# A change to a kernel

A Trainium2 kernel in raw Bass for eight cores. Each change is traced through the code before it is run; then its result is given, and at the end why.

## The inputs

From the reference program:

~~~python
D_MODEL = 1024
BATCH = 8
SEQ = 2048
DEPTH = 1
DEC_BATCH = 128
DEC_SEQ = 1
PAST_LEN = 16384
D_MIX = 2 * D_MODEL
SSD_WIDTH = (3 * D_MIX) // 4
SSD_HEAD_DIM = 64
SSD_HEADS = SSD_WIDTH // SSD_HEAD_DIM
SSD_GROUPS = 4
SSD_HEADS_PER_GROUP = SSD_HEADS // SSD_GROUPS
SSD_STATE = 64
SSD_CONV_W = 4
SSD_CHUNK = 128
CONV_DIM = SSD_WIDTH + 2 * SSD_GROUPS * SSD_STATE
POOL_WIDTH = D_MIX - SSD_WIDTH
POOL_WINDOWS = (2, 4, 8, 16)
POOL_GROUPS = len(POOL_WINDOWS)
POOL_GROUP_DIM = POOL_WIDTH // POOL_GROUPS
POOL_MAX = max(POOL_WINDOWS)
D_FF = 128 * ((8 * D_MODEL // 3 + 127) // 128)
FFN_CONV_W = 3
IN_COLS = SSD_WIDTH + CONV_DIM + SSD_HEADS + POOL_WIDTH
EPS = 1e-6
def setup_inputs(seed: int = 0) -> dict:
    key = jax.random.key(seed)
    ks = jax.random.split(key, 24)
    f32 = jnp.float32
    L = DEPTH
    def nrm(k, shape, scale):
        return jax.random.normal(k, shape, f32) * scale
    dt0 = jnp.exp(jax.random.uniform(ks[10], (L, SSD_HEADS), f32, math.log(1e-3), math.log(1e-1)))
    return {
        "x_prompt": nrm(ks[0], (BATCH, SEQ, D_MODEL), 1.0),
        "x_sample": nrm(ks[1], (DEC_BATCH, DEC_SEQ, D_MODEL), 1.0),
        "state_ssm": nrm(ks[2], (L, DEC_BATCH, SSD_HEADS, SSD_HEAD_DIM, SSD_STATE), 0.1),
        "state_conv": nrm(ks[3], (L, DEC_BATCH, SSD_CONV_W - 1, CONV_DIM), 1.0),
        "state_pool": nrm(ks[4], (L, DEC_BATCH, POOL_MAX - 1, POOL_WIDTH), 1.0),
        "state_ffn_conv": nrm(ks[5], (L, DEC_BATCH, FFN_CONV_W - 1, 2 * D_FF), 1.0),
        "norm1_w": 1.0 + nrm(ks[6], (L, D_MODEL), 0.02),
        "w_in": nrm(ks[7], (L, D_MODEL, IN_COLS), D_MODEL ** -0.5),
        "conv_w": nrm(ks[8], (L, SSD_CONV_W, CONV_DIM), SSD_CONV_W ** -0.5),
        "conv_b": nrm(ks[9], (L, CONV_DIM), 0.02),
        "dt_bias": dt0 + jnp.log(-jnp.expm1(-dt0)),
        "a_log": jnp.log(jax.random.uniform(ks[11], (L, SSD_HEADS), f32, 1.0, 16.0)),
        "d_skip": 1.0 + nrm(ks[12], (L, SSD_HEADS), 0.1),
        "ssd_norm_w": 1.0 + nrm(ks[13], (L, SSD_WIDTH), 0.02),
        "pool_w": nrm(ks[14], (L, POOL_GROUPS, POOL_GROUP_DIM, POOL_GROUP_DIM), POOL_GROUP_DIM ** -0.5),
        "pool_scale": 1.0 + nrm(ks[15], (L, POOL_WIDTH), 0.1),
        "w_out": nrm(ks[16], (L, D_MIX, D_MODEL), D_MIX ** -0.5),
        "norm2_w": 1.0 + nrm(ks[17], (L, D_MODEL), 0.02),
        "w_up": nrm(ks[18], (L, D_MODEL, 2 * D_FF), D_MODEL ** -0.5),
        "ffn_conv_w": nrm(ks[19], (L, FFN_CONV_W, 2 * D_FF), FFN_CONV_W ** -0.5),
        "ffn_conv_b": nrm(ks[20], (L, 2 * D_FF), 0.02),
        "w_down": nrm(ks[21], (L, D_FF, D_MODEL), D_FF ** -0.5),
        "final_norm_w": 1.0 + nrm(ks[22], (D_MODEL,), 0.02),
    }
~~~

## The kernel

This version passes the check below. Parts that the changes do not touch are left out, as marked.

~~~python
import contextlib
import numpy as np
import concourse.bass as bass
import concourse.mybir as mybir
from concourse.bass_utils import run_bass_kernel_spmd
F32 = mybir.dt.float32
BF16 = mybir.dt.bfloat16
AF = mybir.ActivationFunctionType
ALU = mybir.AluOpType
AX = mybir.AxisListType
NCORES = 8
D = 1024
SEQ = 2048
# ... lines 14 to 22 left out
INC = 4120
# ... lines 24 to 35 left out
    def did(self, *event):
        self.count += self.step
        self.table[event] = self.count
        return self.sem, self.step
    def after(self, *event):
        return self.sem, self.table.get(event, 1)
# ... lines 42 to 45 left out
def build_pass(table):
# ... lines 47 to 49 left out
    EI, EO = "ExternalInput", "ExternalOutput"
    x_p = dram("x_p", [SEQ, D], EI)
    x_s = dram("x_s", [NS, D], EI)
# ... lines 53 to 56 left out
    norm1_w = dram("norm1_w", [D // 128, 128], EI)
    w_in = dram("w_in", [D, INC], EI)
# ... lines 59 to 66 left out
    w_out = dram("w_out", [2 * D, D], EI)
    norm2_w = dram("norm2_w", [D // 128, 128], EI)
    w_up = dram("w_up", [D, 2 * DFF], EI)
    ffn_conv_w = dram("ffn_conv_w", [3 * 44, 128], EI)
    ffn_conv_b = dram("ffn_conv_b", [44, 128], EI)
    w_down = dram("w_down", [DFF, D], EI)
    final_norm_w = dram("final_norm_w", [1, D], EI)
    y_p = dram("y_p", [SEQ, D], EO)
    y_s = dram("y_s", [NS, D], EO)
# ... lines 76 to 83 left out
    x2s = dram("x2s", [SEQ + NS, D], "Internal")
# ... lines 85 to 94 left out
    def sb(stack, name, shape, dt=F32):
        return stack.enter_context(nc.sbuf_tensor(name, list(shape), dt))
# ... lines 97 to 103 left out
    vecA = sb(st, "vecA", [128, 112])
# ... lines 105 to 123 left out
    const_dve = signal("const_dve")
# ... lines 125 to 131 left out
    w_out_in = signal("w_out_in", 16)
    smp_pe = signal("smp_pe")
    smp_act = signal("smp_act")
    smp_dve = signal("smp_dve")
# ... lines 136 to 150 left out
    end_act = signal("end_act")
# ... lines 152 to 184 left out
    xin_ld = signal("xin_ld", 16)
# ... lines 186 to 217 left out
    ws = st.enter_context(contextlib.ExitStack())
    WA = sb(st, "WA", [128, 8 * INC + 16 * D], BF16)
# ... lines 220 to 224 left out
    up_block = {cc: b for b, (lo, hi) in enumerate(UPB) for cc in range(lo, hi)}
# ... lines 226 to 241 left out
    w_x_sb = WA[:, 0:8 * XW].rearrange("p (k c) -> p k c", k=8)
    w_z_sb = WA[:, 8 * XW:8 * INC].rearrange("p (k c) -> p k c", k=8)
    w_out_sb = WA[:, 8 * INC:8 * INC + 16 * D].rearrange("p (k c) -> p k c", k=16)
    pw16 = sb(ws, "pw16", [128, 4, 128], BF16)
    junk = sb(ws, "junk", [128, D], BF16)
    ssq = sb(ws, "ssq", [128, 8])
    ssq4 = sb(ws, "ssq4", [128, 4])
    Hs4 = sb(ws, "Hs4", [128, 4, 256])
    Hs = [Hs4[:, i, :].rearrange("p (a n) -> p a n", a=4) for i in range(2)]
    Tb = Hs4[:, 2, :].rearrange("p (a n) -> p a n", a=4)
    Pb = Hs4[:, 3, :].rearrange("p (a n) -> p a n", a=4)
    dtx_r = sb(ws, "dtx_r", [128, 3, P])
    y_r = sb(ws, "y_r", [128, 3, P])
    dec_r = sb(ws, "dec_r", [128, 3])
    B_r = sb(ws, "B_r", [128, NST])
# ... lines 257 to 262 stand in the diff
    hnTs = sb(sst, "hnTs", [128, 8, NS], BF16)
    dt_s = sb(sst, "dt_s", [NS, H])
    zs = sb(sst, "zs", [NS, SSDW])
    Rs = sb(sst, "Rs", [128, 16, NS])
    stc_tok = sb(sst, "stc_tok", [48, CONVD])
    stcT = sb(sst, "stcT", [128, 16, NS, 3])
    accs = sb(sst, "accs", [128, 16, NS])
    tmps = sb(sst, "tmps", [128, 16, NS])
    xa_s = sb(sst, "xa_s", [128, 16, NS])
    xbc_tok = sb(sst, "xbc_tok", [NS, CONVD])
    raw_tok = sb(sst, "raw_tok", [NS, CONVD])
    vTs = sb(sst, "vTs", [128, 4, NS])
    v_tok = sb(sst, "v_tok", [NS, POOLW])
    stp_tok = [sb(sst, f"stp_tok{i}", [120, POOLW]) for i in range(2)]
    stpT = sb(sst, "stpT", [128, 4, NS, 15])
# ... lines 278 to 288 left out
    vec_pieces = [
        (vecA[:, 0:112], [(norm1_w, 8), (norm2_w, 8), (conv_w, 64), (conv_b, 16), (ssd_norm_w, 12), (pool_scale, 4)]),
        (vecB[:, 0:88], [(ffn_conv_w[0:88, :], 88)]),
        (vecB[:, 88:176], [(ffn_conv_w[88:132, :], 44), (ffn_conv_b, 44)]),
    ]
    with nc.Block() as block:
        @block.sync
        def _(e):
            stp_flat = st_pool.rearrange("b j c -> (b j) c")
            for i, (dst, pieces) in enumerate(vec_pieces):
                if i:
                    e.wait_ge(*vec_tr.after(i - 1))
                r0 = 0
                for src, n in pieces:
                    e.dma_start(out=stage_v[r0:r0 + n, :], in_=src).then_inc(*vec_in[i].did(r0))
# ... lines 304 to 309 stand in the diff
                    e.dma_start(out=stc_tok[:], in_=st_conv.rearrange("b k c -> (b k) c")).then_inc(*stc_ld.did())
                    for q in range(2):
                        e.dma_start(out=stp_tok[q][:], in_=stp_flat[q * 120:(q + 1) * 120, :]).then_inc(*stp_ld.did(q))
            e.wait_ge(*smp_act.after("tok_raw", 3))
            e.dma_start(out=conv_s[:, 2, :], in_=raw_tok[:]).then_inc(*smp_out.did("conv"))
            e.wait_ge(*smp_act.after("v_tok"))
            e.dma_start(out=pool_s[:, 14, :], in_=v_tok[:]).then_inc(*smp_out.did("pool"))
            e.wait_ge(*smp_dve.after("dtx"))
            e.dma_start(out=scr_dtx, in_=dtx_s[:]).then_inc(*spread_st.did("dtx"))
            e.wait_ge(*smp_act.after("dec"))
            e.dma_start(out=scr_dec, in_=dec_s).then_inc(*spread_st.did("dec"))
            for rep in range(2):
                e.dma_start(out=scr_B[:, rep::2, :],
                            in_=xbc_tok[:, 1536:1792].rearrange("p (g n) -> p g n", g=4)).then_inc(*spread_st.did("B", rep))
                e.dma_start(out=scr_C[:, rep::2, :],
# ... lines 325 to 339 left out
        def _(e):
# ... lines 341 to 345 left out
            e.wait_ge(*const_made.after("tri1"))
            e.affine_select(tri[:], tri[:], [[1, 128]], ALU.is_ge, 0.0,
                            base=0, channel_multiplier=-1).then_inc(*const_made.did("tri"))
            e.memset(ones[:], 1.0).then_inc(*const_made.did("ones"))
            e.memset(negtri[:], NEGBIG).then_inc(*const_made.did("negtri1"))
            e.wait_ge(*const_made.after("negtri1"))
            e.affine_select(negtri[:], negtri[:], [[-1, 128]], ALU.is_gt, 0.0,
                            base=0, channel_multiplier=1).then_inc(*const_made.did("negtri"))
            e.iota(invc[:], [[1, 16]], base=1, channel_multiplier=0,
                   allow_small_or_imprecise_dtypes=True).then_inc(*const_made.did("invc"))
            for kc in range(8):
                e.dma_start(out=w_x_sb[:, kc, :],
                            in_=w_in[kc * 128:(kc + 1) * 128, SSDW:INC]).then_inc(*w_xbc_in.did(kc))
            for g in range(4):
                e.dma_start(out=pw16[:, g, :], in_=pool_w[g]).then_inc(*w_pool_in.did(g))
# ... lines 361 to 369 stand in the diff
                e.activation(col, col, AF.Ln, scale=1.0 / n, bias=eps_t[0:rows, :]).then_inc(*smp_act.did(ev, "ln"))
                e.wait_ge(*smp_act.after(ev, "ln"))
                e.activation(col, col, AF.Exp, scale=-0.5).then_inc(*smp_act.did(ev, "rstd"))
            e.wait_ge(*bc_in.total())
            e.activation(a_bc[:], a_bc[:], AF.Exp).then_inc(*const_act.did("a"))
            e.wait_ge(*xs_in_ld.after("norm"))
            e.activation(junk[0:NS, :], xs_in[:], AF.Square, accum_out=ssq[0:NS, 2:3]).then_inc(*smp_act.did("sq"))
            e.wait_ge(*const_dve.after("eps"))
            e.wait_ge(*smp_act.after("sq"))
            rstd(ssq[0:NS, 2:3], D, NS, "norm")
            e.wait_ge(*smp_act.after("norm", "rstd"))
            e.activation(xs_in[:], xs_in[:], AF.Copy, scale=ssq[0:NS, 2:3]).then_inc(*smp_act.did("xn"))
            e.wait_ge(*smp_dve.after("dt_bias"))
            e.activation(dt_s[:], dt_s[:], AF.Exp).then_inc(*smp_act.did("dt_exp"))
            e.wait_ge(*smp_act.after("dt_exp"))
# ... lines 385 to 389 left out
            for which, dst in (("tok_raw", raw_tok), ("tok_xbc", xbc_tok)):
                for q in range(4):
                    e.wait_ge(*smp_pe.after(which, q))
                    e.activation(dst[:, q * 512:(q + 1) * 512], ps[0:NS, q % 2, :],
# ... lines 394 to 398 left out
            e.activation(v_tok[:], ps[0:NS, 2, :], AF.Copy).then_inc(*smp_act.did("v_tok"))
            e.dma_start(out=pool_s[:, 0:14, :], in_=st_pool[:, 1:15, :]).then_inc(*old_st.did("pool"))
            for g in range(4):
                e.wait_ge(*smp_pe.after("pool", g))
                e.activation(ycatTs[:, 12 + g, :], ps[:, 7, 64 + g * NS:64 + (g + 1) * NS], AF.Copy,
                             scale=pscale[:, g:g + 1]).then_inc(*smp_act.did("pool", g))
            e.wait_ge(*smp_dve.after("dtA"))
            e.activation(dec_s, dtA_s, AF.Exp).then_inc(*smp_act.did("dec"))
            e.wait_ge(*smp_pe.after("z", 2))
            e.activation(zs[:], ps[0:NS, 3:6, :].rearrange("p a b -> p (a b)"), AF.Silu).then_inc(*smp_act.did("zs"))
        @block.vector
        def _(e):
            e.wait_ge(*const_made.after("tri"))
            e.tensor_copy(identb[:], ident[:]).then_inc(*const_dve.did("identb"))
            e.tensor_copy(tri16[:], tri[:]).then_inc(*const_dve.did("tri16"))
# ... lines 414 to 422 stand in the diff
                e.wait_ge(*smp_pe.after("hn_tr", half))
                e.tensor_tensor(hnTs[:, half * 4:half * 4 + 4, :],
                                ps[:, half, 0:4 * NS].rearrange("p (k t) -> p k t", k=4),
                                bc(n1w[:, half * 4:half * 4 + 4].unsqueeze(2), [128, 4, NS]),
# ... lines 427 to 432 stand in the diff
                              ps[:, half, 0:384].rearrange("p (c x) -> p c x", c=8)).then_inc(*smp_dve.did("stcT", half))
            cw3 = vecA[:, 16:80].rearrange("p (k c) -> p k c", k=4)
            def bcw(k):
                return bc(cw3[:, k, :].unsqueeze(2), [128, 16, NS])
            e.wait_ge(*smp_act.after("Rs"))
            e.tensor_tensor(accs[:], Rs[:], bcw(3), ALU.mult).then_inc(*smp_dve.did("acc", 3))
            e.wait_ge(*smp_dve.after("acc", 3))
            e.tensor_tensor(accs[:], accs[:], bc(vecA[:, 80:96].unsqueeze(2), [128, 16, NS]),
                            ALU.add).then_inc(*smp_dve.did("acc_b"))
            for k in range(3):
                e.wait_ge(*(smp_dve.after("acc", k - 1) if k else smp_dve.after("acc_b")))
                e.tensor_tensor(tmps[:], stcT[:, :, :, k], bcw(k), ALU.mult).then_inc(*smp_dve.did("tap", k))
# ... lines 445 to 450 stand in the diff
                              ps[:, c % 2, 0:240]).then_inc(*smp_dve.did("stpT", c))
            e.wait_ge(*smp_act.after("vTs"))
            for g in range(4):
                w = 2 << g
                e.wait_ge(*(smp_dve.after("mTs", g - 1) if g else smp_dve.after("stpT", 3)))
                e.tensor_reduce(wsum[:], stpT[:, g, :, 15 - (w - 1):15], AX.X, ALU.add).then_inc(*smp_dve.did("wred", g))
                e.wait_ge(*smp_dve.after("wred", g))
                e.tensor_tensor(wsum[:], wsum[:], vTs[:, g, :], ALU.add).then_inc(*smp_dve.did("wsum", g))
                e.wait_ge(*smp_dve.after("wsum", g))
                e.scalar_tensor_tensor(mTs[:, g, :], wsum[:], 1.0 / w, vTs[:, g, :],
                                       ALU.mult, ALU.subtract).then_inc(*smp_dve.did("mTs", g))
            e.wait_ge(*smp_act.after("dt"))
            e.tensor_tensor(dtA_s, dt_s[:], a_bc[0:NS, :], ALU.mult).then_inc(*smp_dve.did("dtA"))
            e.wait_ge(*smp_act.after("tok_xbc", 3))
            e.tensor_tensor(dtx_s[:].rearrange("p (h d) -> p h d", h=H),
                            xbc_tok[:, 0:SSDW].rearrange("p (h d) -> p h d", h=H),
                            bc(dt_s[:].unsqueeze(2), [NS, H, P]), ALU.mult).then_inc(*smp_dve.did("dtx"))
            e.tensor_tensor(xD_s[:].rearrange("p (h d) -> p h d", h=H),
                            xbc_tok[:, 0:SSDW].rearrange("p (h d) -> p h d", h=H),
                            bc(D_bc[0:NS, :].unsqueeze(2), [NS, H, P]), ALU.mult).then_inc(*smp_dve.did("xD"))
            e.wait_ge(*spread_ld.total())
            e.tensor_tensor(bc_r[:], B_r[:], C_r[:], ALU.mult).then_inc(*smp_dve.did("bc"))
            e.wait_ge(*smp_dve.after("bc"))
            e.tensor_reduce(cb_r[:], bc_r[:], AX.X, ALU.add).then_inc(*smp_dve.did("cb_r"))
# ... lines 475 to 486 stand in the diff
                    kc = half * 4 + q
                    t = e.transpose(ps[:, half, q * NS:(q + 1) * NS], xs_in[:, kc * 128:(kc + 1) * 128], ident[0:NS, 0:NS])
                t.then_inc(*smp_pe.did("hn_tr", half))
            e.wait_ge(*smp_dve.after("hn", 1))
            e.wait_ge(*w_xbc_in.total())
            for kc in range(8):
                m = e.matmul(ps[0:NS, 2, 0:H], hnTs[:, kc, :], w_x_sb[:, kc, 2048:2072], start=kc == 0, stop=kc == 7)
            m.then_inc(*smp_pe.did("dt"))
            for c in range(16):
                col = c * 128
                for kc in range(8):
# ... lines 498 to 503 stand in the diff
                    t = e.transpose(ps[:, half, q * 48:(q + 1) * 48],
                                    stc_tok[0:48, (half * 8 + q) * 128:(half * 8 + q + 1) * 128], ident[0:48, 0:48])
                t.then_inc(*smp_pe.did("stc_tr", half))
            e.wait_ge(*smp_dve.after("stcT", 1))
            e.wait_ge(*smp_act.after("Rs"))
            for which, src in (("tok_raw", Rs), ("tok_xbc", xa_s)):
                if which == "tok_xbc":
                    e.wait_ge(*smp_act.after("xa"))
                for q4 in range(4):
                    if (which, q4) not in (("tok_raw", 0), ("tok_raw", 1)):
                        e.wait_ge(*smp_act.after("tok_raw" if which == "tok_raw" or q4 < 2 else "tok_xbc", (q4 - 2) % 4))
# ... lines 515 to 520 stand in the diff
                for kc in range(8):
                    m = e.matmul(ps[:, 7, c * NS:(c + 1) * NS], w_x_sb[:, kc, col:col + 128], hnTs[:, kc, :],
                                 start=kc == 0, stop=kc == 7)
            m.then_inc(*smp_pe.did("v"))
            e.wait_ge(*smp_act.after("vTs"))
            for q in range(4):
                t = e.transpose(ps[0:NS, 2, q * 128:(q + 1) * 128], vTs[:, q, :], ident[:])
            t.then_inc(*smp_pe.did("v_tr"))
            e.wait_ge(*stp_ld.total())
            e.wait_ge(*smp_act.after("tok_xbc", 3))
            for c in range(4):
                if c >= 2:
                    e.wait_ge(*smp_dve.after("stpT", c - 2))
                for i in range(2):
                    t = e.transpose(ps[:, c % 2, i * 120:(i + 1) * 120], stp_tok[i][0:120, c * 128:(c + 1) * 128],
                                    ident[0:120, 0:120])
                t.then_inc(*smp_pe.did("stp_tr", c))
            e.wait_ge(*w_pool_in.total())
            for g in range(4):
                e.wait_ge(*smp_dve.after("mTs", g))
                if g:
                    e.wait_ge(*smp_act.after("pool", g - 1))
                e.matmul(ps[:, 7, 64 + g * NS:64 + (g + 1) * NS], pw16[:, g, :], mTs[:, g, :]).then_inc(*smp_pe.did("pool", g))
            e.wait_ge(*w_z_in.total())
            for g3 in range(3):
                for kc in range(8):
                    m = e.matmul(ps[0:NS, 3 + g3, :], hnTs[:, kc, :], w_z_sb[:, kc, g3 * 512:(g3 + 1) * 512],
                                 start=kc == 0, stop=kc == 7)
                m.then_inc(*smp_pe.did("z", g3))
# ... lines 550 to 556 stand in the diff
    Cz = [sb(pst, f"Cz{i}", [128, 4, T1], BF16) for i in range(2)]
    hnT = [hnA[:, i] for i in range(2)]
    Rst = [sb(pst, f"Rst{i}", [128, 3 + T1]) for i in range(4)]
    Acc6 = sb(pst, "Acc6", [128, 6 * T1])
    Acc = [Acc6[:, i * T1:(i + 1) * T1] for i in range(6)]
    xc = [sb(pst, f"xc{i}", [128, 4, T1], BF16) for i in range(2)]
    halo = sb(pst, "halo", [128, 16, 3])
    BT16 = sb(pst, "BT16", [128, 2, T1], BF16)
    V = sb(pst, "V", [128, 4, 15 + T1])
    SA = [sb(pst, f"SA{g}", [128, 15 + T1]) for g in range(2)]
    SB = sb(pst, "SB", [128, 15 + T1])
    mT16 = sb(pst, "mT16", [128, 4, T1], BF16)
    dt_tok = [sb(pst, f"dt_tok{i}", [128, 2 * H]) for i in range(2)]
    lndt = [sb(pst, f"lndt{i}", [128, 2 * H]) for i in range(2)]
    sm = [sb(pst, f"sm{i}", [128, 3, 2 * H]) for i in range(2)]
    nacum = [sb(pst, f"nacum{i}", [128, 2 * H]) for i in range(2)]
    dtA = sb(pst, "dtA", [128, 2 * H])
    dtA16 = [sb(pst, f"dtA16{i}", [128, 2, 2 * H], BF16) for i in range(2)]
    w2 = [sb(pst, f"w2{i}", [128, 2 * H]) for i in range(2)]
    cdecH = [sb(pst, f"cdecH{i}", [128, 2, 12]) for i in range(2)]
    xw = sb(pst, "xw", [128, SSDW], BF16)
    CBsb = sb(pst, "CBsb", [128, 4, 128], BF16)
    EM = [sb(pst, f"EM{i}", [128, 4, 128], BF16) for i in range(4)]
    y1b = sb(pst, "y1b", [128, 2, 512], BF16)
    xD = sb(pst, "xD", [128, 2, 512], BF16)
    D16 = sb(pst, "D16", [128, H], BF16)
    ss = [sb(pst, f"ss{i}", [128, 5]) for i in range(2)]
    prime = sb(pst, "prime", [128, 1])
    H32 = sb(pst, "H32", [128, 768])
    H16 = sb(pst, "H16", [128, 768], BF16)
    ycatS = sb(pst, "ycatS", [128, 12, 128], BF16)
    ycatP = sb(pst, "ycatP", [128, 4, T1], BF16)
# ... lines 589 to 592 left out
    NCH = SEQ // 128
    SUMS = []
# ... lines 595 to 611 left out
    def is_normed(c):
        return 0 <= c < NCH + 4
# ... lines 614 to 633 left out
    def wait(e, sig, *event):
        if event in sig.table:
            e.wait_ge(*sig.after(*event))
    y_tok = Acc6[0:NS, :]
    x_smp = xin[0:NS, :]
# ... lines 639 to 642 left out
    with nc.Block() as block:
# ... lines 644 to 761 left out
        def out_proj(e, c, lo, hi):
            if not is_chunk(c):
                return
            for i in range(lo, hi):
                hh, kc = i // 16, i % 16
                if i == 0:
                    if c == 0:
                        e.wait_ge(*w_out_in.total())
# ... lines 770 to 777 left out
                m = e.matmul(ps[:, 6 + hh, :], lhs, w_out_sb[:, kc, hh * 512:(hh + 1) * 512], start=kc == 0, stop=kc == 15)
                if kc == 15:
                    m.then_inc(*out_mm.did(c, hh))
        def hn_transpose(e, c, half):
            if not is_normed(c):
# ... lines 783 to 787 left out
            for i in range(4):
                kc = half * 4 + i
                m = e.transpose(ps[:, 3 - half, i * 128:(i + 1) * 128], xin[:, kc * 128:(kc + 1) * 128], ident[:])
# ... lines 791 to 847 left out
        def sample_transpose(e):
            e.wait_ge(*end_act.after("yn"))
# ... lines 850 to 854 left out
        def sample_out(e):
            e.wait_ge(*end_dve.after("ycat"))
            for hh in range(2):
                for kc in range(16):
                    m = e.matmul(ps[0:NS, 4 + hh, :], ycatTs[:, kc, :], w_out_sb[:, kc, hh * 512:(hh + 1) * 512],
# ... lines 860 to 874 left out
        def _(e):
# ... lines 876 to 947 left out
        def end_scales(e, c):
# ... lines 949 to 953 left out
            for a in range(2):
                src = sm[t % 2][a * 64:(a + 1) * 64, 2, :].rearrange("p (j jj x) -> p j jj x", j=2, jj=2)
                dst = cdecH[t % 2][a * 64:(a + 1) * 64, :, :].rearrange("p j (jj r) -> p j jj r", jj=2)
                m = e.activation(dst, src[:, :, :, 6 * a:6 * a + 6], AF.Copy)
# ... lines 958 to 989 left out
        def group_silu(e, c, i):
# ... lines 991 to 1005 left out
            if q == 3:
                wait(e, cb_mmed, 2 * t - 1)
                wait(e, chan_tr, t - 1, 3)
                dst = BT16[:, gi - 12, :]
            else:
                m = 3 * t + q - 2
                wait(e, chan_tr, m // 3, m % 3)
                dst = xc[(3 * t + q) % 2][:, gi % 4, :]
            e.activation(dst, Acc[n % 6], AF.Silu, bias=cb(gi)).then_inc(*chan_act.did(t, gi))
# ... lines 1015 to 1024 left out
        def hn_square(e, c):
            if not is_normed(c):
                return
            e.wait_ge(*xin_ld.after(c))
            wait(e, norm_act, c - 1, "sq")
            wait(e, y_act, c - 5, "sq", 1)
# ... lines 1031 to 1033 left out
            e.activation(junk[:], xin[:], AF.Square, scale=D ** -0.5, accum_out=ss[c % 2][:, 4:5]).then_inc(*norm_act.did(c, "sq"))
        def rstd(e, c):
            cols = slice(0 if is_chunk(c - 1) else 4, 5 if is_normed(c + 4) else 4)
# ... lines 1037 to 1039 left out
            wait(e, y_act, c - 1, "sq", 1)
            wait(e, y_dve, c - 1, "sq", 3)
            wait(e, norm_act, c + 4, "sq")
# ... lines 1043 to 1045 left out
        def hn_scale(e, c):
            if not is_normed(c):
                return
            wait(e, norm_act, c - 4, "rstd")
            e.activation(xin[:], xin[:], AF.Copy, scale=ss[c % 2][:, 4:5]).then_inc(*norm_act.did(c, "xn"))
# ... lines 1051 to 1071 left out
            if not is_chunk(c + 1):
                return
            wait(e, proj_mm, "z", c, b)
            wait(e, y_tr, c - 1, b)
            e.activation(zy[(c + 1) % 2][:, b * 512:(b + 1) * 512], ps[:, proj_bank("z", c, b), :],
                         AF.Silu).then_inc(*proj_free.did("z", c, b))
        def state_cast(e, c):
            if not is_chunk(c) or c == NCH - 1:
                return
            wait(e, ssd_dve, c, "state", 1)
            wait(e, ssd_mm, c, "yoff", 2)
            e.activation(H16[:], H32[:], AF.Copy).then_inc(*ssd_act.did(c, "H16"))
        def y_square(e, c, g):
            if not is_chunk(c):
                return
# ... lines 1087 to 1093 stand in the diff
            if not is_chunk(c) or c % 2 == 0:
                return
            t = c // 2
            wait(e, pool_mm, t, half)
            wait(e, out_mm, c - 2, 1)
            for g in (2 * half, 2 * half + 1):
                m = e.activation(ycatP[:, g, :], ps[:, proj_bank("p", c, half), (g % 2) * T1:(g % 2 + 1) * T1], AF.Copy,
                                 scale=pscale[:, g:g + 1])
            m.then_inc(*proj_free.did("p", c, half))
        def cb_copy(e, c):
            if not is_chunk(c):
                return
            wait(e, cb_mmed, c)
            wait(e, ssd_dve, c - 1, "M", 5)
            e.activation(CBsb[:].rearrange("p g l -> p (g l)"), ps[:, 7, :], AF.Copy).then_inc(*cb_act.did(c))
        def sample_rstd(e):
            e.wait_ge(*end_ld.after("y"))
            for g in range(4):
                if g:
                    e.wait_ge(*end_act.after("sq", g - 1))
                else:
                    e.wait_ge(*norm_act.after(NCH + 3, "sq"))
                    e.wait_ge(*y_act.after(NCH - 2, "sq", 1))
                e.activation(junk[0:NS, 0:384], y_tok[:, g * 384:(g + 1) * 384], AF.Square,
                             accum_out=ssq4[0:NS, g:g + 1]).then_inc(*end_act.did("sq", g))
            col = ssq4[0:NS, :]
            e.wait_ge(*end_act.after("sq", 3))
            e.activation(col, col, AF.Ln, scale=1.0 / 384, bias=eps_t[0:NS, :]).then_inc(*end_act.did("ln"))
            e.wait_ge(*end_act.after("ln"))
            e.activation(col, col, AF.Exp, scale=-0.5).then_inc(*end_act.did("rstd"))
            e.wait_ge(*end_act.after("rstd"))
            for g in range(4):
                yg = y_tok[:, g * 384:(g + 1) * 384]
                m = e.activation(yg, yg, AF.Copy, scale=ssq4[0:NS, g:g + 1])
            m.then_inc(*end_act.did("yn"))
# ... lines 1129 to 1133 left out
            e.wait_ge(*tail_pe.after("pool"))
            e.activation(tail_pool[0:15, :], ps[0:15, 4, :], AF.Copy).then_inc(*tail_act.did("pool"))
        @block.scalar
        def _(e):
            for c in SLOTS:
                exp_sums(e, c)
                decay_exp(e, c, 0)
                chan_tok(e, c - 1, 2 if c % 2 == 0 else None)
                group_tap(e, c - 1, 8)
                decay_exp(e, c, 1)
                group_tap(e, c - 1, 9)
                end_scales(e, c)
                y_square(e, c - 1, 0)
                y_square(e, c - 1, 1)
                decay_exp(e, c, 2)
# ... lines 1149 to 1161 stand in the diff
                    group_silu(e, c - 1, 6)
                    group_silu(e, c - 1, 7)
                gate_silu(e, c, 0)
                group_tap(e, c, 2)
                group_silu(e, c, 0)
                group_silu(e, c, 1)
                pool_scale_out(e, c, 0)
                group_tap(e, c, 3)
                hn_scale(e, c + 4)
                gate_silu(e, c, 1)
                group_tap(e, c, 4)
                group_silu(e, c, 2)
                group_silu(e, c, 3)
                group_tap(e, c, 5)
                group_silu(e, c, 4)
# ... lines 1177 to 1200 left out
        def y_off(e, c, b):
# ... lines 1202 to 1206 left out
            wait(e, y_dve, c - 1, "sq", 3)
# ... lines 1208 to 1255 left out
        def y_square2(e, c, g):
# ... lines 1257 to 1259 left out
            wait(e, y_dve, c - 1, "sq", 3) if g == 2 else wait(e, y_dve, c, "sq", 2)
            yg = zy[c % 2][:, g * 384:(g + 1) * 384]
            e.scalar_tensor_tensor(y1b[:, c % 2, 0:384], yg, 1.0 / 384, yg, ALU.mult, ALU.mult,
                                   accum_out=ss[(c + 1) % 2][:, g:g + 1]).then_inc(*y_dve.did(c, "sq", g))
# ... lines 1264 to 1293 left out
        def hn_evict(e, c, half):
            if not is_normed(c):
# ... lines 1296 to 1352 left out
        def window_mean(e, c, g):
# ... lines 1354 to 1356 left out
            wait(e, win_pool, t, "sum", LASTSUM[g])
# ... lines 1358 to 1368 left out
        def state_step(e, c, k):
            for i in steps(c)[k:k + 1]:
                s, rows = step_rows(i)
                wait(e, h_pool, i, "hc")
                e.tensor_reduce(y_r[:, s, rows], Pb, AX.X, ALU.add).then_inc(*h_dve.did(i, "y"))
                wait(e, h_pool, i, "xb")
                e.scalar_tensor_tensor(Hs[i % 2], Hs[i % 2], dec_r[:, s:s + 1], Tb,
                                       ALU.mult, ALU.add).then_inc(*h_dve.did(i, "h"))
        def sample_gated(e):
# ... lines 1378 to 1385 left out
            e.tensor_tensor(flat, flat, Hs4[:, 0, 0:3 * P], ALU.add).then_inc(*h_dve.did("D"))
            e.wait_ge(*h_dve.after("D"))
# ... lines 1388 to 1400 left out
        def _(e):
            e.tensor_copy(D16[:], D_bc[:]).then_inc(*init_dve.did())
            for c in SLOTS:
                chunk_scales(e, c)
                y_off(e, c, 0)
                mix(e, c, 0)
                y_off(e, c, 1)
                mix(e, c, 1)
                state_step(e, c, 0)
                gated(e, c, 0)
                mix(e, c, 2)
                y_scale2(e, c - 1)
                y_off(e, c, 2)
                mix(e, c, 3)
                residual(e, c - 2, 0)
                gated(e, c, 1)
# ... lines 1417 to 1423 stand in the diff
                gated(e, c, 2)
                y_evict(e, c - 1, 0)
                y_evict(e, c - 1, 1)
                window_mean(e, c, 0)
                window_mean(e, c, 2)
# ... lines 1429 to 1438 stand in the diff
                window_mean(e, c, 1)
                window_mean(e, c, 3)
                hn_evict(e, c + 4, 1)
                dt_bias_add(e, c)
                dt_sums(e, c)
                b_evict(e, c)
# ... lines 1445 to 1450 stand in the diff
            residual(e, NCH - 1, 1)
        def history_load(e, n):
            if not 0 <= n < 16 * NT1:
                return
            wait(e, conv_dve, n - 4, 2)
            wait(e, conv_pool, n - 4, "save")
            wait(e, conv_pool, n - 16, "save")
            wait(e, init_pool, "halo")
            e.tensor_copy(Rst[n % 4][:, 0:3], halo[:, CONV_ORDER[n % 16], :]).then_inc(*conv_pool.did(n, "load"))
        def history_save(e, n):
            wait(e, conv_act, n, "raw")
            e.wait_ge(*conv_pool.after(n, "load"))
            e.tensor_copy(halo[:, CONV_ORDER[n % 16], :], Rst[n % 4][:, T1:T1 + 3]).then_inc(*conv_pool.did(n, "save"))
        def weigh_x(e, c):
# ... lines 1465 to 1482 left out
        def window_sum(e, c, n):
            g, step, lo, src, dst = SUMS[n]
# ... lines 1485 to 1492 left out
            if step > 1:
                e.wait_ge(*win_pool.after(t, "sum", n - 1))
            else:
                wait(e, win_pool, t, "shift", g)
            e.tensor_tensor(dst[:, lo:L], src[:, lo:L], src[:, lo - step:L - step], ALU.add).then_inc(*win_pool.did(t, "sum", n))
        def window_shift(e, c, g):
# ... lines 1499 to 1502 left out
            wait(e, win_pool, t - 1, "sum", LASTSUM[g])
            e.tensor_copy(V[:, g, 0:15], V[:, g, T1:T1 + 15]).then_inc(*win_pool.did(t, "shift", g))
        def state_terms(e, c, k):
            for i in steps(c)[k:k + 1]:
                s, rows = step_rows(i)
# ... lines 1508 to 1511 left out
                e.tensor_tensor(Tb, bc(dtx_r[:, s, rows].unsqueeze(2), [128, PC, NST]), bc(B_r[:].unsqueeze(1), [128, PC, NST]),
                                ALU.mult).then_inc(*h_pool.did(i, "xb"))
        @block.gpsimd
        def _(e):
# ... lines 1516 to 1525 left out
            for c in SLOTS:
# ... lines 1527 to 1538 left out
                for i in range(10):
# ... lines 1540 to 1543 left out
                        weigh_x(e, c)
                    if i == 0 and c == NCH - 2:
                        load_up(e, 2)
                    elif i == 0 and c == NCH - 1:
                        wait(e, proj_mm, "z", NCH - 2, 2)
                        load_up(e, 5)
                    if i == 1:
                        state_terms(e, c, 1)
                    elif i == 4:
                        state_terms(e, c, 2)
                    for n in ((0, 3, 4), (1, 2, 5), (6, 7), (8, 9), (), (), (), (), (), ())[i]:
                        window_sum(e, c, n)
                    if i == 5:
                        window_shift(e, c, 0)
                        window_shift(e, c, 2)
# ... lines 1559 to 1564 stand in the diff
                    load_up(e, 0)
                    load_up(e, 1)
                elif c == NCH - 2:
                    load_up(e, 3)
                    load_up(e, 4)
                elif c == NCH - 1:
                    load_up(e, 6)
                    load_up(e, 7)
            wait(e, out_mm, NCH - 1, 1)
            for b in range(UP_EARLY, len(UPB)):
                load_up(e, b)
        def rows_in(e, c):
            wait(e, x2_st, c - 1)
            wait(e, win_dve, 0)
            e.dma_start(out=xres[:], in_=x_p[c * 128:(c + 1) * 128, :]).then_inc(*xres_ld.did(c))
# ... lines 1580 to 1582 left out
        def state_load(e, i):
            if i >= NIT:
                return
            s, rows = step_rows(i)
            if i >= 2:
                e.wait_ge(*h_st[i % 2].after(i - 2))
            e.dma_start(out=Hs4[:, i % 2, :], in_=ssm_in[:, s, rows.start * NST:rows.stop * NST]).then_inc(*h_ld[i % 2].did(i))
        def state_store(e, i):
            s, rows = step_rows(i)
            e.wait_ge(*h_dve.after(i, "h"))
            e.dma_start(out=ssm_out[:, s, rows.start * NST:rows.stop * NST], in_=Hs4[:, i % 2, :]).then_inc(*h_st[i % 2].did(i))
        def sample_back(e, src, i, what):
            e.wait_ge(*h_st[i].after(NIT - 2 + i))
            e.dma_start(out=Hs4[:, i, 0:3 * P], in_=src.rearrange("b (j f) -> (b j) f", j=8)).then_inc(*end_ld.did(what))
        @block.sync
        def _(e):
            state_load(e, 0)
            state_load(e, 1)
            for c in SLOTS:
# ... lines 1602 to 1608 stand in the diff
                    e.dma_start(out=xin[:], in_=(x_p if c + 4 < NCH else x2s)[r0:r0 + 128, :]).then_inc(*xin_ld.did(c + 4))
                if is_chunk(c - 2):
                    rows_in(e, c - 2)
                for k, i in enumerate(steps(c)):
                    if k == 1 and is_chunk(c - 2):
                        rows_out(e, c - 2)
                    state_store(e, i)
                    state_load(e, i + 2)
                if not steps(c) and is_chunk(c - 2):
                    rows_out(e, c - 2)
                if c == NCH - 3:
                    sample_back(e, scr_xD, 0, "D")
                    sample_back(e, scr_z, 1, "z")
                elif c == NCH - 2:
                    e.wait_ge(*h_dve.after("gated"))
# ... lines 1624 to 1643 left out
    pst.close()
    ws.close()
    fst = contextlib.ExitStack()
    w_dn_sb = sb(fst, "w_dn_sb", [128, 22, D], BF16)
    halo2 = sb(fst, "halo2", [128, 44, 2])
    ssq2 = sb(fst, "ssq2", [128, 8])
    fnw_bc = sb(fst, "fnw_bc", [128, D])
# ... lines 1651 to 1655 left out
    xb = sb(fst, "xb", [128, 2, D])
    xr = WA[:, up_at:up_at + 4 * D].bitcast(F32).rearrange("p (a b) -> p a b", a=2)
# ... lines 1658 to 1669 left out
    SJ = 4
# ... lines 1671 to 1680 left out
    with nc.Block() as block:
# ... lines 1682 to 1706 left out
        def norm_rows(e, t, j, n):
            x, sq = xb[0:n, j % 2, :], ssq2[0:n, j:j + 1]
# ... lines 1709 to 1712 left out
            e.activation(junk2[0:n], halves(x), AF.Square, accum_out=sq).then_inc(*f_norm_act.did(t, j, "sq"))
            e.wait_ge(*f_norm_act.after(t, j, "sq"))
            e.activation(sq, sq, AF.Ln, scale=1.0 / D, bias=eps_t[0:n, :]).then_inc(*f_norm_act.did(t, j, "ln"))
            e.wait_ge(*f_norm_act.after(t, j, "ln"))
            e.activation(sq, sq, AF.Exp, scale=-0.5).then_inc(*f_norm_act.did(t, j, "rstd"))
            e.wait_ge(*f_norm_act.after(t, j, "rstd"))
            e.activation(x, x, AF.Copy, scale=sq).then_inc(*f_norm_act.did(t, j, "xn"))
        def final_rstd(e, t, j):
            n = 128 if j < SJ else NS
            sq = ssq2[0:n, 5 + j % 2:6 + j % 2]
# ... lines 1723 to 1725 left out
            e.activation(junk2[0:n], halves(xr[0:n, j % 2, :]), AF.Square, accum_out=sq).then_inc(*dn_act.did(t, j, "sq"))
            e.wait_ge(*dn_act.after(t, j, "sq"))
            e.activation(sq, sq, AF.Ln, scale=1.0 / D, bias=eps_t[0:n, :]).then_inc(*dn_act.did(t, j, "ln"))
            e.wait_ge(*dn_act.after(t, j, "ln"))
            e.activation(sq, sq, AF.Exp, scale=-0.5).then_inc(*dn_act.did(t, j, "rstd"))
# ... lines 1731 to 1746 left out
        def hn_evict2(e, t, j, n):
            dst = hnA[:, j // 2, :, j % 2 * 128:j % 2 * 128 + n] if j < SJ else hnS[:]
            for half in range(2):
                e.wait_ge(*f_hn_tr.after(t, j, half))
                e.tensor_tensor(dst[:, half * 4:half * 4 + 4, :],
# ... lines 1752 to 1798 left out
        def _(e):
# ... lines 1800 to 1836 left out
        def _(e):
            e.memset(halo2[:], 0.0).then_inc(*halo2_made.did())
            e.wait_ge(*halo2_made.after())
            for t in range(NT2):
                for fc in range(22):
# ... lines 1842 to 1849 left out
                    for half in range(2):
# ... lines 1851 to 1854 left out
                        elif t:
                            e.wait_ge(*up_dve.after(t - 1, 20 + fc, half, 1))
                            if fc == 1:
                                e.wait_ge(*dn_act.after(t - 1, 3, "sq"))
# ... lines 1859 to 1865 left out
        def _(e):
# ... lines 1867 to 1910 left out
        def _(e):
# ... lines 1912 to 1959 left out
        def _(e):
# ... lines 1961 to 2022 left out
def kernel(x_prompt, x_sample, state_ssm, state_conv, state_pool, state_ffn_conv,
           norm1_w, w_in, conv_w, conv_b, dt_bias, a_log, d_skip, ssd_norm_w,
           pool_w, pool_scale, w_out, norm2_w, w_up, ffn_conv_w, ffn_conv_b, w_down,
# ... lines 2026 to 2030 left out
    shared = {
# ... lines 2032 to 2041 left out
        "w_out": f(w_out)[0],
# ... lines 2043 to 2047 left out
        "final_norm_w": f(final_norm_w).reshape(1, D),
# ... lines 2049 to 2052 left out
    for c in range(NCORES):
        sl = slice(c * NS, (c + 1) * NS)
        m = dict(shared)
        m["x_p"] = xp[c]
# ... lines 2057 to 2067 left out
    y_sample = cat("y_s").reshape(NCORES * NS, 1, D)
# ... lines 2069 to 2078 left out
~~~

## The check

Each version is built for the chip and then run in the instruction-level simulator with its race detector on. The run must end, and the outputs must be finite and agree with the reference within bounds. A version can fail by a data race, a semaphore race, a deadlock, NaN or inf, wrong values, a read of memory that it has not written, or a refusal by the build. The simulator fills memory that was never written with NaN and refuses most reads of bytes that still belong to an earlier tile. The race detector takes semaphore waits and drains, with what follows from them, as order. Queue order serves between TensorE's matmuls and transposes, except in the row-tile case below; on another engine it does not order a compute instruction's write after an earlier compute instruction's read, whatever the distance. It also counts as data races, when nothing orders them, two engines on one PSUM bank and 32-partition quadrant, reads included; two matmuls from different row tiles of one tiling mode into one bank and quadrant; and two Pool instructions in which different Q7 cores both read or both write the same 16 partitions, the cores being counted from each operand's start partition. A wait on an engine's compute instruction covers its earlier compute instructions. Most reads of SBUF or PSUM bytes last written under another tensor's name are refused, padding included.

## Change 1, to the kernel above

~~~diff
--- before.py
+++ after.py
@@ -257,6 +257,7 @@
     C_r = sb(ws, "C_r", [128, NST])
     cb_r = sb(ws, "cb_r", [128, 1])
     ycatTs = sb(ws, "ycatTs", [128, 16, NS], BF16)
+    xin = sb(ws, "xin", [128, D])
     sst = contextlib.ExitStack()
     stage_v = sb(sst, "stage_v", [128, 128])
     xs_in = sb(sst, "xs_in", [NS, D])
@@ -304,6 +305,7 @@
                     r0 += n
                 if i == 0:
                     e.dma_start(out=xs_in[:], in_=x_s).then_inc(*xs_in_ld.did("norm"))
+                    e.dma_start(out=xin[:], in_=x_p[0:128, :]).then_inc(*xin_ld.did(0))
                     e.dma_start(out=a_bc[:], in_=a_log.partition_broadcast(128)).then_inc(*bc_in.did("a"))
                     e.dma_start(out=dtb_bc[:], in_=dt_bias.partition_broadcast(128)).then_inc(*bc_in.did("dtb"))
                     e.dma_start(out=D_bc[:], in_=d_skip.partition_broadcast(128)).then_inc(*bc_in.did("D"))
@@ -361,9 +363,6 @@
             for kc in range(8):
                 e.dma_start(out=w_z_sb[:, kc, :],
                             in_=w_in[kc * 128:(kc + 1) * 128, 0:SSDW]).then_inc(*w_z_in.did(kc))
-            for kc in range(16):
-                e.dma_start(out=w_out_sb[:, kc, :],
-                            in_=w_out[kc * 128:(kc + 1) * 128, :]).then_inc(*w_out_in.did(kc))
         @block.scalar
         def _(e):
             def rstd(col, n, rows, ev):
@@ -414,9 +413,11 @@
             e.memset(eps_t[:], EPS).then_inc(*const_dve.did("eps"))
             e.wait_ge(*const_made.after("invc"))
             e.reciprocal(invc[:], invc[:]).then_inc(*const_dve.did("invc"))
-            for i, (dst, pieces) in enumerate(vec_pieces):
+            def vectors(i):
+                dst, pieces = vec_pieces[i]
                 e.wait_ge(*vec_tr.after(i))
                 e.tensor_copy(dst, ps[:, 7, 0:sum(n for _, n in pieces)]).then_inc(*const_dve.did("vec", i))
+            vectors(0)
             e.wait_ge(*const_act.after("a"))
             e.tensor_scalar(a_bc[:], a_bc[:], -1.0, None, ALU.mult).then_inc(*const_dve.did("a"))
             for half in range(2):
@@ -427,6 +428,7 @@
                                 ALU.mult).then_inc(*smp_dve.did("hn", half))
             e.wait_ge(*smp_pe.after("dt"))
             e.tensor_tensor(dt_s[:], ps[0:NS, 2, 0:H], dtb_bc[0:NS, :], ALU.add).then_inc(*smp_dve.did("dt_bias"))
+            vectors(1)
             for half in range(2):
                 e.wait_ge(*smp_pe.after("stc_tr", half))
                 e.tensor_copy(stcT[:, half * 8:half * 8 + 8, :, :].rearrange("p c b k -> p c (b k)"),
@@ -445,6 +447,7 @@
                 e.wait_ge(*smp_dve.after("tap", k))
                 e.tensor_tensor(accs[:], accs[:], tmps[:],
                                 ALU.add).then_inc(*smp_dve.did(*(("acc", k) if k < 2 else ("conv",))))
+            vectors(2)
             for c in range(4):
                 e.wait_ge(*smp_pe.after("stp_tr", c))
                 e.tensor_copy(stpT[:, c, :, :].rearrange("p b j -> p (b j)"),
@@ -475,12 +478,13 @@
         @block.tensor
         def _(e):
             e.wait_ge(*const_made.after("ident"))
-            for i, (dst, pieces) in enumerate(vec_pieces):
-                rows = sum(n for _, n in pieces)
+            def vectors(i):
+                rows = sum(n for _, n in vec_pieces[i][1])
                 e.wait_ge(*vec_in[i].total())
                 if i:
                     e.wait_ge(*const_dve.after("vec", i - 1))
                 e.transpose(ps[:, 7, 0:rows], stage_v[0:rows, :], ident[0:rows, 0:rows]).then_inc(*vec_tr.did(i))
+            vectors(0)
             e.wait_ge(*smp_act.after("xn"))
             for half in range(2):
                 for q in range(4):
@@ -498,6 +502,7 @@
                     m = e.matmul(ps[:, 6, c * NS:(c + 1) * NS], w_x_sb[:, kc, col:col + 128], hnTs[:, kc, :],
                                  start=kc == 0, stop=kc == 7)
             m.then_inc(*smp_pe.did("xbc"))
+            vectors(1)
             e.wait_ge(*stc_ld.after())
             for half in range(2):
                 for q in range(8):
@@ -515,6 +520,7 @@
                     for q in range(4):
                         t = e.transpose(ps[0:NS, q4 % 2, q * 128:(q + 1) * 128], src[:, q4 * 4 + q, :], ident[:])
                     t.then_inc(*smp_pe.did(which, q4))
+            vectors(2)
             e.wait_ge(*const_dve.after("vec", 2))
             for c in range(4):
                 col = 2072 + c * 128
@@ -550,7 +556,6 @@
     sst.close()
     pst = contextlib.ExitStack()
     xres = sb(pst, "xres", [128, D])
-    xin = sb(pst, "xin", [128, D])
     zy = [sb(pst, f"zy{i}", [128, SSDW]) for i in range(2)]
     x_tok = [sb(pst, f"x_tok{i}", [128, 2, SSDW], BF16) for i in range(2)]
     Bz = [sb(pst, f"Bz{i}", [128, 2, 4, 128], BF16) for i in range(2)]
@@ -1087,7 +1092,7 @@
             wait(e, y_dve, c, "gated", g)
             wait(e, norm_act, c + 4, "sq") if g == 0 else wait(e, y_act, c, "sq", 0)
             if c == NCH - 1:
-                wait(e, end_act, "sq", 3)
+                e.wait_ge(*end_act.after("sq", 3))
             e.activation(junk[:, 0:384], zy[c % 2][:, g * 384:(g + 1) * 384], AF.Square, scale=384 ** -0.5,
                          accum_out=ss[(c + 1) % 2][:, g:g + 1]).then_inc(*y_act.did(c, "sq", g))
         def pool_scale_out(e, c, half):
@@ -1149,13 +1154,13 @@
                 group_tap(e, c, 0)
                 hn_square(e, c + 4)
                 rstd(e, c)
-                if c == NCH - 1:
-                    sample_rstd(e)
                 decay_exp(e, c, 3)
                 y_scale(e, c - 1, 1)
                 group_tap(e, c, 1)
                 decay_exp(e, c, 4)
                 decay_exp(e, c, 5)
+                if c == NCH - 1:
+                    sample_rstd(e)
                 softplus(e, c)
                 silu_table(e, c)
                 if c % 2:
@@ -1417,7 +1422,6 @@
                 mix(e, c, 4)
                 mix(e, c, 5)
                 conv(e, c, (0, 1))
-                state_step(e, c, 1)
                 residual(e, c - 2, 1)
                 if c == NCH:
                     sample_residual(e)
@@ -1429,10 +1433,10 @@
                 conv(e, c, (2, 3))
                 state_add(e, c, 0)
                 state_add(e, c, 1)
+                state_step(e, c, 1)
                 y_evict(e, c - 1, 2)
                 dt_split(e, c)
                 conv(e, c, (4, 5))
-                state_step(e, c, 2)
                 if c == NCH - 2:
                     sample_gated(e)
                 hn_evict(e, c + 4, 0)
@@ -1445,6 +1449,7 @@
                 conv(e, c, (6, 7))
                 y_square2(e, c, 2)
                 y_square2(e, c, 3)
+                state_step(e, c, 2)
                 if c == NCH - 1:
                     sample_evict(e)
             residual(e, NCH - 1, 0)
@@ -1559,6 +1564,10 @@
                     elif i == 7:
                         window_shift(e, c, 1)
                         window_shift(e, c, 3)
+                if c in (-2, -1):
+                    for q in range(2 * c + 4, 2 * c + 6):
+                        e.dma_start(out=w_out_sb[:, 4 * q:4 * q + 4, :],
+                                    in_=w_out[q * 512:(q + 1) * 512, :].rearrange("(k p) c -> p k c", p=128)).then_inc(*w_out_in.did(q))
                 if c == NCH - 3:
                     wait(e, proj_mm, "g", NCH - 3, 9)
                     wait(e, dt_mm, NT1 - 1, "dt")
@@ -1602,7 +1611,7 @@
                 if c == NCH:
                     wait(e, hn_tr, NCH + 3, 1)
                     e.dma_start(out=x_smp, in_=x_s).then_inc(*end_ld.did("x"))
-                if is_normed(c + 4):
+                if is_normed(c + 4) and c + 4:
                     wait(e, hn_tr, c + 3, 1)
                     wait(e, x2_st, c + 4 - NCH)
                     r0 = (c + 4) % NCH * 128
~~~

### Trace

1. The diff, hunk by hunk.
 - `xin` (4096 B per partition) goes from `pst` to `ws`, so it also exists during the sample block.
 - The first sync block gains a DMA `x_p[0:128]` into `xin`, `xin_ld.did(0)`.
 - The first Pool block loses 16 `w_out` DMAs.
 - DVE: the loop of three `vec` copies becomes `vectors(0)` early, `vectors(1)` after `dt_bias`, `vectors(2)` after the conv. PSUM bank 7 and `const_dve` are touched.
 - PE: its three `vec` transposes are split likewise: before `hn_tr`, after `xbc`, after `tok_xbc`.
 - `y_square`: `wait` becomes `e.wait_ge` on `end_act`.
 - `sample_rstd` moves after `decay_exp(e, c, 5)`.
 - `state_step(e, c, 1)` and `(e, c, 2)` move later on DVE.
 - The second Pool block gets four `w_out` DMAs in slots -2 and -1.
 - The sync slot loop skips the load for `c + 4 == 0`.

2. `xin` space and bytes. In the main phase `ws` and `pst` are both open, so the sum there is unchanged. In the sample phase it adds 4 KiB to `ws` plus `sst`; the printed `sst` tensors come to about 50 KiB and `WA` to 98,688 B, so space is not a worry. The name is still `xin`, first written by the new DMA, first read by `hn_square(e, 0)` behind `e.wait_ge(*xin_ld.after(c))`.

3. `xin_ld` values. `did(0)` gives 16 in the first block. The slot loop then gives 32 for row block 1, whose DMA waits for `hn_tr` of block 0. With `and c + 4`, block 0 is not loaded twice. Can a wait for 16 be met by another DMA? No: the DMA for block 1 is issued only after block 0 has been normed and transposed. A semaphore carried across the two blocks is already in use: `w_out_in` was incremented in the first and is waited in the second.

4. `w_out` quarters. For c = -2, `range(0, 2)`; for c = -1, `range(2, 4)`; so q = 0..3, four kc each, 16 in all. The rearranged source is [128, 4, 1024] and the destination [128, 4, 1024], F32 to BF16, issued from GpSimd, which the Trainium skill gives as the engine for a casting DMA. The reader waits `w_out_in.total()` at c == 0, i == 0, now 64. `sample_out` follows on the same PE queue. The list SLOTS is left out, but block 0 being normed at `c + 4 == 0` makes it start at -4. This closes.

5. Deadlock among the `vec` steps? Sync loads piece 1 after `vec_tr` 0 and piece 2 after `vec_tr` 1, and `vec_tr` 1 now comes after `xbc`. The loads `xs_in`, `stc_tok` and `stp_tok` all sit under `if i == 0`, so none is stuck behind it. PE `vectors(1)` waits for `vec` 0, done early. DVE `vectors(1)` stands after `dt_bias`, which needs only PE `dt`. PE `vectors(2)` waits for `vec` 1; the `tok_xbc` transposes before it need `xa` and so DVE `conv`, which precedes DVE `vectors(2)`. No cycle shows.

6. Bank 7. PE `vectors(1)` overwrites bank 7 behind `const_dve.after("vec", 0)`, `vectors(2)` behind `vec` 1, and `v` behind `const_dve.after("vec", 2)`. `hn_tr` uses banks 0 and 1, `dt` bank 2, `xbc` bank 6. Bank 7 is ordered.

7. Which order went away with the split? `vectors(0)` on DVE is `e.tensor_copy(dst, ps[:, 7, ...])` with dst `vecA[:, 0:112]`. The next DVE work is `a_bc` times -1, then, for half 0, `e.tensor_tensor(hnTs[...], ps[:, half, ...], bc(n1w[:, half * 4:...]...)`. The definition of `n1w` is left out, but `norm1_w` is the first piece of eight columns in `vecA`, so `n1w` is columns 0 to 7 of `vecA`. This is a read of bytes that DVE wrote two instructions earlier.

8. Before the change, PE waited `const_dve.after("vec", 0)` and then `("vec", 1)` ahead of its second and third `vec` transposes, and only then issued `hn_tr`. So DVE's wait on `hn_tr` carried the completion of `vec` 0. Now PE runs `vectors(0)`, whose `if i:` skips the wait, and goes straight to `e.wait_ge(*smp_act.after("xn"))` and `hn_tr`.

9. Does another chain supply it? DVE waits are `const_act.after("a")` and `smp_pe.after("hn_tr", half)`. ACT's `a` waits only `bc_in`. ACT's `xn` chain waits `xs_in_ld`, its own events and `const_dve.after("eps")`; `eps` comes before `vec` 0 on DVE, and a wait covers earlier instructions, not later ones. `vec_tr` 0 is waited before the copy, not after it. The hunk prints the DVE lines from `eps` to `for half` without a gap, and the following two lines are printed too, so no wait is hidden there. For half 1 nothing is added either.

10. Does queue order on DVE close it? The Trainium skill says the drain after a Vector op does not make a same-engine read-after-write safe and asks for a semaphore; it also reports that one intervening DVE op removed the stale read in measurement. Here `a_bc`'s `tensor_scalar` intervenes, so values would probably be right. The detector, however, takes semaphore waits and drains as order, with queue order serving between TensorE's matmuls and transposes, except in the row-tile case. The printed code elsewhere puts a self-wait on many such pairs, as `acc` and `wsum` do. The write and the read of `vecA` are thus unordered for it.

11. Other readers of `vecA`: `bcw(3)` waits ACT `Rs`, hence PE `xbc`, hence `hn` 1 on DVE, which is later than `vec` 0; covered. `pscale` on ACT comes after PE `pool`, which waits for DVE `mTs`, covered as well.

12. `sample_rstd`: it still runs in slot NCH-1, after `hn_square(e, NCH+3)`, and waits that `sq`. `y_square` for NCH-1 runs in slot NCH and its wait on `end_act` `sq` 3 is then met by earlier ACT work. This closes.

13. `state_step`: step 1 now follows `window_mean` 0 and 2, `conv` (2, 3) and the `state_add` calls. Pool reaches `state_terms(e, c, 2)` at i == 4; the window sums lie at i = 0..3 before it. The place of `weigh_x`, and the history loads within the ten trips, are left out, so a cycle through them cannot be shown or excluded. Step 2 falls after `sample_gated` in the slot order, but `sample_back` in slot NCH-3 already waits for the last stores, so no steps remain in slot NCH-2.

14. Weighing: the missing order between the `vec` 0 copy and the first `hn` multiply occurs on every run in the sample block, earlier than anything from the slot loop. The doubt is whether the detector accepts a DVE read after a write at distance two. The forecast is a data race on `vecA` columns 0 to 7.

Verdict before the run: it fails with a data race (chance of passing: 27 in 100).

### Result

The version failed with a data race.

~~~text
RaceCondition: Single-core race (core 0)
READ(vecA) without proper synchronization with prior op WRITE(vecA) which is DVE instruction #5, but this READ is only synchronized with DVE instructions through #3.
Prior Instruction I-186 : DVE TensorCopy out=[dt.float32@vecA_set:[[112, 128], [1, 112]]] in=[dt.float32@ps_set+3584:[[4096, 128], [1, 112]]]  update:S[const_dve]++1
Current Instruction I-190 : DVE TensorTensor out=[dt.bfloat16@hnTs_set:[[128, 128], [1, 64]]] in=[dt.float32@ps_set:[[4096, 128], [1, 64]], dt.float32@vecA_set:[[112, 128], [1, 4], [0, 16]]] op=AluOpType.mult  update:S[smp_dve]++1
Prior Instruction Traceback:
  File
~~~

## Trying a fix

Steps 7 to 10 found this fault. Prior I-186, DVE #5, is the `vec` 0 copy into `vecA`; current I-190 is the half 0 `hn` multiply reading `n1w`. "Through #3" is the `eps` memset, carried by `xn`. DVE needs its own wait for `vec` 0.

~~~diff
--- before.py
+++ after.py
@@ -421,4 +421,5 @@
             e.wait_ge(*const_act.after("a"))
             e.tensor_scalar(a_bc[:], a_bc[:], -1.0, None, ALU.mult).then_inc(*const_dve.did("a"))
+            e.wait_ge(*const_dve.after("vec", 0))
             for half in range(2):
                 e.wait_ge(*smp_pe.after("hn_tr", half))
~~~

The wait orders the copy into `vecA` before both `hn` multiplies, and later readers inherit it through `hn_tr`, `dt` and `xbc`. It adds no increment, bytes or cycle, since the copy stands earlier on DVE. The remaining risk is a second fault hidden so far, most likely in the moved `state_step` calls, whose partners on Pool are partly left out. That risk is moderate. Chance of passing: 82 in 100.

The patched version passed the check.

The run confirms the order for both `hn` multiplies and shows no second fault; the version was not run on a chip. The patch cures the fault and keeps the whole change. PE could instead wait for `vec` 0 before `hn_tr`, so "DVE needs its own wait" is too strong. The forecast's "inherit it through `hn_tr`" is false: `hn_tr` waits for ACT `xn`; PE takes the order from `e.wait_ge(*smp_dve.after("hn", 1))`.

## Why change 1 failed

The check decides the case: semaphore waits and drains order accesses, and queue order serves between TensorE's matmuls and transposes, except in the row-tile case, not between a DVE write and a later DVE read. Before the change, PE waited for `vec` 0 ahead of its later `vec` transposes and so ahead of `hn_tr`. After it, both stand behind `hn_tr`, so the DVE wait on `hn_tr` reaches only the `eps` memset. The Trainium skill reports one intervening DVE op as enough in measurement; the `a_bc` `tensor_scalar` intervenes, so a chip would likely read right values (not run).

The trace in hindsight. The forecast of a data race on `vecA` was right, and by the true cause. Steps 8 and 9 decided it: one names the lost carrier, the other shows that no other chain reaches the copy.

The result bears out step 10 and settles the doubt of step 14: the detector rejects this read although another DVE instruction intervenes. Step 7 rested on the left-out definition of `n1w`; the message confirms that the multiply reads `vecA`. The passing run agrees with step 11, since the one added wait sufficed for the later readers.

Steps 3 and 4 lean on left-out parts of the slot loop and `SLOTS`, and step 13 left a cycle open. The patched version keeps those changes and passed, so no deadlock or race came from them in this check.

To carry over. When a wait on one engine is moved later, list every instruction on other engines that had relied on it indirectly. For a Vector read of what Vector wrote before, find a semaphore path or a drain that covers that write; a path from the write or from a later Vector compute instruction does, and one from an earlier instruction does not.
